# A change to a kernel

A Trainium2 kernel in raw Bass. Each change is traced through the code before it is run; then its result is given, and at the end why.

## The inputs

From the reference program:

~~~python
D_MODEL = 1024
BATCH = 1
SEQ = 1024
DEPTH = 1
BRANCH_WIDTH = D_MODEL // 2
N_BRANCH = 3
FOX_HEAD_DIM = 64
FOX_HEADS = BRANCH_WIDTH // FOX_HEAD_DIM
FOX_BLOCK = 128
FOX_FORGET_BIAS = 2.0
ML_HEADS = 4
ML_DV = BRANCH_WIDTH // ML_HEADS
ML_DQK = ML_DV // 2
ML_CONV = 4
ML_CHUNK = 128
HG_HEADS = 4
HG_DV = BRANCH_WIDTH // HG_HEADS
HG_DK = 128
HG_CHUNK = 64
N_EXPERTS = 64
N_GROUPS = 8
TOPK_GROUPS = 4
TOP_K = 8
D_FF_EXPERT = D_MODEL // 4
D_FF_SHARED = D_MODEL // 4
ROUTE_SCALE = 2.5
MOE_BLOCK = 256
EPS = 1e-6
IN_SPLITS = (
    FOX_HEADS * FOX_HEAD_DIM, FOX_HEADS * FOX_HEAD_DIM, FOX_HEADS * FOX_HEAD_DIM, FOX_HEADS,
    2 * ML_HEADS * ML_DQK, ML_HEADS * ML_DV, ML_HEADS, ML_HEADS, ML_HEADS * ML_DV,
    HG_HEADS * HG_DK, HG_HEADS * HG_DK, HG_HEADS * HG_DV, HG_HEADS * HG_DV,
    N_BRANCH * D_MODEL,
)
kernel_name = "hybrid_fox_mlstm_hgrn2_moe_adaln"
_drawn_inputs = setup_inputs
def setup_inputs(seed: int = 0) -> dict:
    key = jax.random.key(seed)
    ks = jax.random.split(key, 32)
    f32 = jnp.float32
    D = D_MODEL
    def nrm(k, shape, scale):
        return jax.random.normal(k, shape, f32) * scale
    return {
        "x": nrm(ks[0], (BATCH, SEQ, D), 1.0),
        "c": nrm(ks[1], (BATCH, D), 1.0),
        "ada_w": nrm(ks[2], (DEPTH, D, 6 * D), 0.5 * D ** -0.5),
        "ada_b": nrm(ks[3], (DEPTH, 6 * D), 0.02),
        "norm1_g": 1.0 + nrm(ks[4], (DEPTH, D), 0.05),
        "norm2_g": 1.0 + nrm(ks[5], (DEPTH, D), 0.05),
        "w_in": nrm(ks[6], (DEPTH, D, D_IN), D ** -0.5),
        "fox_bf": FOX_FORGET_BIAS + nrm(ks[7], (DEPTH, FOX_HEADS), 0.5),
        "fox_q_g": 1.0 + nrm(ks[8], (DEPTH, FOX_HEAD_DIM), 0.05),
        "fox_k_g": 1.0 + nrm(ks[9], (DEPTH, FOX_HEAD_DIM), 0.05),
        "mlstm_conv": nrm(ks[10], (DEPTH, ML_CONV, 2 * ML_HEADS * ML_DQK), ML_CONV ** -0.5),
        "mlstm_bi": nrm(ks[11], (DEPTH, ML_HEADS), 0.1),
        "mlstm_bf": jnp.linspace(3.0, 6.0, ML_HEADS, dtype=f32)[None, :] + nrm(ks[12], (DEPTH, ML_HEADS), 0.1),
        "mlstm_norm_g": 1.0 + nrm(ks[13], (DEPTH, ML_HEADS * ML_DV), 0.05),
        "hgrn_lower_bounds": nrm(ks[14], (DEPTH, HG_HEADS * HG_DK), 0.1),
        "hgrn_norm_g": 1.0 + nrm(ks[15], (DEPTH, HG_HEADS * HG_DV), 0.05),
        "w_branch": nrm(ks[16], (DEPTH, N_BRANCH, BRANCH_WIDTH, D), BRANCH_WIDTH ** -0.5),
        "w_out": nrm(ks[17], (DEPTH, D, D), D ** -0.5),
        "router_w": nrm(ks[18], (DEPTH, D, N_EXPERTS), D ** -0.5),
        "router_bias": nrm(ks[19], (DEPTH, N_EXPERTS), 0.01),
        "exp_w1": nrm(ks[20], (DEPTH, N_EXPERTS, D, D_FF_EXPERT), D ** -0.5),
        "exp_w3": nrm(ks[21], (DEPTH, N_EXPERTS, D, D_FF_EXPERT), D ** -0.5),
        "exp_w2": nrm(ks[22], (DEPTH, N_EXPERTS, D_FF_EXPERT, D), D_FF_EXPERT ** -0.5),
        "sh_w1": nrm(ks[23], (DEPTH, D, D_FF_SHARED), D ** -0.5),
        "sh_w3": nrm(ks[24], (DEPTH, D, D_FF_SHARED), D ** -0.5),
        "sh_w2": nrm(ks[25], (DEPTH, D_FF_SHARED, D), D_FF_SHARED ** -0.5),
    }
def setup_inputs(seed=0):
    import zlib
    import numpy as np
    out = dict(_drawn_inputs(seed))
    spreads = {}
    factors = {'fox_q_g': 5.725,
     'fox_k_g': 4.974,
     'mlstm_bi': 8.0,
     'mlstm_norm_g': 4.455,
     'hgrn_norm_g': 3.579}
    for name, (base, spread) in spreads.items():
        noise = np.random.default_rng([zlib.crc32(name.encode()), seed]).standard_normal(out[name].shape)
        drawn = base * np.exp(spread * noise) if base else spread * noise
        out[name] = jnp.asarray(drawn.astype(out[name].dtype))
    for name, factor in factors.items():
        out[name] = (out[name] * factor).astype(out[name].dtype)
    return out
~~~

## The kernel

This version passes the check below. Parts that the changes do not touch are left out, as marked.

~~~python
from contextlib import ExitStack
import concourse.bass as bass
from concourse import mybir
F32 = mybir.dt.float32
I32 = mybir.dt.int32
U32 = mybir.dt.uint32
BF16 = mybir.dt.bfloat16
ALU = mybir.AluOpType
ACT = mybir.ActivationFunctionType
AX = mybir.AxisListType
P = 128
BW = 512
EPS = 1e-6
NEG = -1.0e30
FAR = 2048
HALF = 64
WIDE = 256
def layer_kernel(nc, a, out):
    T, D = a["x"].shape[1:]
    NT, KD = T // P, D // P
# ... lines 21 to 23 left out
    MV = W // MH
    MQ = MV // 2
    HH = W // P
    TAPS = a["mlstm_conv"].shape[1]
    NE = a["router_w"].shape[2]
    NG, TOPG, TOPK, ROUTE = 8, 4, 8, 2.5
    GE = NE // NG
    FF = a["exp_w1"].shape[3]
    FK = FF // P
    assert a["x"].shape[0] == 1 and a["w_in"].shape[0] == 1
    assert W == BW and MH * MQ * 2 == BW and 2 * FF == BW and D == 2 * BW and NT == 8 and KD == 8
    w_in = a["w_in"][0]
    y_out = out[0]
    widths = [W, W, W, FH, 2 * MH * MQ, W, MH, MH, W, W, W, W, W, 3 * D]
    names = ["fq", "fk", "fv", "ff", "mqk", "mv", "mi", "mf", "mo", "hf", "hq", "hi", "hg", "gates"]
    col = {n: sum(widths[:j]) for j, n in enumerate(names)}
    ctx = ExitStack()
    with ctx:
        sb = lambda name, shape, dt=F32: ctx.enter_context(nc.sbuf_tensor(name, shape, dt))
        sem = lambda name: ctx.enter_context(nc.semaphore(name))
# ... lines 44 to 48 left out
        h2_d = dram("h2_d", [T, D])
        mod_d = dram("mod_d", [4, D])
        list_d = dram("list_d", [P * NE * NT, 2])
        psum = ctx.enter_context(nc.psum_tensor("psum", [P, 8, BW], F32))
        bank = lambda b: psum[:, b, :]
        banks = lambda b, n, **kw: psum[:, b:b + n, :].rearrange("p b n -> p (b n)")
        HT_N, RING_N = KD * T, 3 * 8 * BW
        mem = sb("mem", [P, HT_N + RING_N + 27648])
        hT = mem[:, 0:HT_N].rearrange("p (k t) -> p k t", k=KD)
        ring = mem[:, HT_N:HT_N + RING_N].rearrange("p (a b n) -> p a b n", a=3, b=8)
        work = mem[:, HT_N + RING_N:HT_N + RING_N + 27648]
        ident = sb("ident", [P, P])
# ... lines 61 to 66 left out
        vcol = sb("vcol", [P, 88])
# ... lines 68 to 76 left out
        stat = sb("stat", [P, 64])
# ... lines 78 to 81 left out
        def view(at, *shape):
            n = 1
            for s in shape:
                n *= s
            v = work[:, at:at + n]
            if len(shape) == 2:
                v = v.rearrange("p (a b) -> p a b", b=shape[1])
# ... lines 89 to 95 stand in the diff
        eqf = view(24800, P)
        tokI = view(25000, NT).bitcast(I32)
        qT, kT, vf = view(0, 4, T), view(4096, 4, T), view(8192, NT, W)
        pl = [[view(12288 + 1024 * (2 * j + z), T) for z in range(2)] for j in range(2)]
# ... lines 100 to 129 left out
        xin = [view(12288 + 1024 * j, D) for j in range(2)]
        g1b, a2b, b2b = (view(at, D) for at in (25600, 15360, 16384))
        g2b = view(10368, D)
        x2 = [view(at, D) for at in (18432, 19456, 25600, 26624, 14336)]
        h2 = [view(20480 + 1024 * j, D) for j in range(2)]
        rwt = view(23680, KD, NE)
        shw2 = [view(17408, D), view(22528, D)]
# ... lines 137 to 158 left out
        UP_N, DOWN_N = 2 * KD * FF, FK * D
# ... lines 160 to 165 left out
        xg = [[view(12288, D), view(13312, D)], [view(20480, D), view(9248, D)]]
        xgT = view(14336, KD, 2 * P)
        ob = [[view(18432, D), view(19456, D)], [view(7168, D), view(21504, D)]]
# ... lines 169 to 180 left out
        NADA, NLATE = 4, 4 * D // (BW // 2)
# ... lines 182 to 184 left out
        place = {b: n for n, b in enumerate(order)}
# ... lines 186 to 212 left out
        whole, sem = sem, lambda name: early.enter_context(nc.semaphore(name))
        s_x = [sem(f"s_x{i}") for i in range(2)]
        s_ada3 = sem("s_ada3")
        s_wsm, s_vec, s_ring = sem("s_wsm"), sem("s_vec"), [whole(f"s_ring{i}") for i in range(3)]
        s_iota, s_pconst, s_dconst = sem("s_iota"), sem("s_pconst"), sem("s_dconst")
        s_dve, s_act, s_pool = whole("s_dve"), whole("s_act"), whole("s_pool")
# ... lines 219 to 226 stand in the diff
        s_rd = whole("s_rd")
        s_pj, s_ev = sem("s_pj"), sem("s_ev")
        s_st = [sem(f"s_st{i}") for i in range(4)]
        s_qn, s_qt, s_qe = sem("s_qn"), sem("s_qt"), sem("s_qe")
# ... lines 231 to 243 left out
        sem = whole
# ... lines 245 to 261 left out
        e_Ta, e_Tb, e_xTa, e_xTb, e_H, e_si, e_hid, e_hT, e_hc, e_O, e_ob = (
            two(n) for n in ("Ta", "Tb", "xTa", "xTb", "H", "si", "hid", "hT", "hc", "O", "ob"))
# ... lines 264 to 268 left out
        class Chain:
            def __init__(self, eng, s):
                self.eng, self.s, self.n = eng, s, 0
            def __call__(self, ins):
                self.n += 1
                ins.then_inc(self.s, 1)
                self.eng.wait_ge(self.s, self.n)
        def block_ready(eng, b):
            if b == ("ada", 3):
                eng.wait_ge(s_ada3, 16)
                return
            n = sum(NDMA.get(f"{k}{j}", 1) for k, j in order[place[b] % 3:place[b] + 1:3])
            eng.wait_ge(s_ring[place[b] % 3], 16 * n)
        def block_done(eng, b):
# ... lines 283 to 285 left out
            elif kind == "w":
                eng.wait_ge(s_pj, 8 * (j + 1))
            elif kind == "wb":
# ... lines 289 to 294 left out
        def rms_scale(link, ss, width, out_):
            v, n = nc.vector, ss.shape[1]
            x, y, z = (newton[:, j, 0:n] for j in range(3))
            link(v.tensor_scalar(x, ss, 1.0 / width, EPS, ALU.mult, ALU.add))
            link(v.tensor_scalar(y.bitcast(I32), x.bitcast(I32), -0.5, float(0x5F3759DF), ALU.mult, ALU.add))
            for step in range(3):
                link(v.tensor_tensor(z, y, y, ALU.mult))
                link(v.scalar_tensor_tensor(out=z, in0=z, scalar=-0.5, in1=x, op0=ALU.mult, op1=ALU.mult))
                link(v.scalar_tensor_tensor(out=out_ if step == 2 else y, in0=z, scalar=1.5, in1=y, op0=ALU.add, op1=ALU.mult))
        def rms_one(link, ss, width, out_):
# ... lines 305 to 308 left out
            for step, scale in enumerate((1.0, -2.0, 16.0)):
                link(v.tensor_scalar(z, y, y, x, ALU.mult, ALU.mult))
                link(v.scalar_tensor_tensor(out=out_ if step == 2 else y, in0=z, scalar=-3.0 * scale * scale, in1=y,
# ... lines 312 to 329 left out
        def _(sp):
# ... lines 331 to 336 left out
            for n in range(2):
                sp.dma_start(xs[:, 4 * n:4 * n + 4, :],
# ... lines 339 to 341 left out
            def load_block(n):
                kind, j = order[n]
                if n >= 3:
                    block_done(sp, order[n - 3])
                dst = ring[:, n % 3]
                if kind == "ada":
                    src = ada_columns_of(j)
# ... lines 349 to 354 stand in the diff
                elif kind == "wo":
                    src = a["w_out"][0][:, BW * j:BW * (j + 1)].rearrange("(k p) n -> p k n", p=P)
                else:
                    sp.dma_start(dst[:, :, 0:FF], a["sh_w1"][0].rearrange("(p k) f -> p k f", k=KD)).then_inc(s_ring[n % 3], 16)
                    src, dst = a["sh_w3"][0].rearrange("(p k) f -> p k f", k=KD), dst[:, :, FF:2 * FF]
                sp.dma_start(dst, src).then_inc(s_ring[n % 3], 16)
# ... lines 361 to 371 left out
            for dst, name in ((gq, "fox_q_g"), (gk, "fox_k_g"), (gml, "mlstm_norm_g"), (ghg, "hgrn_norm_g")):
                sp.dma_start(dst[:, :], a[name].partition_broadcast(P).rearrange("b o n -> b (o n)")).then_inc(s_nd, 16)
# ... lines 374 to 437 left out
        def _(pool):
# ... lines 439 to 443 left out
            link(g.memset(ident[:, :], 0.0))
            link(g.memset(ones[:, :], 1.0))
            link(g.memset(foxmask[:, :], 0.0))
            g.affine_select(out=ident[:, :], in_=ident[:, :], compare_op=ALU.not_equal, fill=1.0, base=0,
# ... lines 448 to 546 left out
            def load_mod(dst, n, s):
                g.dma_start(dst, mod_d[n:n + 1, :].partition_broadcast(P).rearrange("b o d -> b (o d)")).then_inc(s, 16)
            pool.wait_ge(h_S, 8 * HH)
            for n in range(48):
                br, j, half = n // 16, n // 2 % 8, n % 2
# ... lines 552 to 589 left out
            pool.sem_inc(e_clear, 1)
# ... lines 591 to 626 left out
            pool.sem_inc(e_go, 1)
# ... lines 628 to 634 left out
            pool.sem_inc(e_go, 1)
# ... lines 636 to 639 left out
            def fetch_ahead(it, q):
# ... lines 641 to 643 left out
                with pool.If(n_3 > 0):
                    pool.wait_ge(e_Tb[0], now)
                    pool.wait_ge(e_idx, now)
                    pool.sem_inc(e_go, 1)
# ... lines 648 to 650 left out
            def add_rows(n, p, weighed):
                added.wait(e_sc)
                pool.sem_inc(e_go, 1)
                added.up()
                with pool.If(n > HALF):
                    with pool.If(n > P):
# ... lines 657 to 659 left out
                        pool.sem_inc(e_go, 1)
# ... lines 661 to 667 left out
                    pool.sem_inc(e_go, 1)
                    scatter(ob[0][p], put[:, p, 0:1], P).then_inc(e_sc, 16)
                with pool.Else():
                    pool.wait_ge(e_ob[0], weighed)
                    pool.sem_inc(e_go, 1)
# ... lines 673 to 689 left out
            pool.sem_inc(e_go, 1)
        @block.tensor
        def _(pe):
            t = nc.tensor
            def ada_products(j):
                block_ready(pe, ("ada", j))
                if j == 0:
                    pe.wait_ge(s_cond, 1)
                if j >= 2:
                    pe.wait_ge(s_part, j - 1)
                w = slot(("ada", j))
                for k in range(KD):
                    mm = t.matmul(psum[64 * (k % 2):64 * (k % 2) + 64, 4 + j % 2, :], condp[:, k, :], w[:, k, :],
                                  start=(k < 2), stop=(k >= KD - 2))
# ... lines 704 to 710 stand in the diff
                                  start=True, stop=True)
                mm.then_inc(s_mod, 1)
            def late_columns(b):
                pe.wait_ge(s_late, b + 1)
                for c in range(2):
                    mm = t.matmul(psum[:, 7, 256 + 2 * b + c:257 + 2 * b + c], late[b % 2][:, c * P:(c + 1) * P], ones[:, 0:1],
                                  start=True, stop=True)
                mm.then_inc(s_mod, 1)
# ... lines 719 to 731 stand in the diff
                        l, r = w[:, k, (v // 2) * P:(v // 2 + 1) * P], hT[:, k, (v % 2) * BW:(v % 2 + 1) * BW]
                    else:
                        l, r = hT[:, k, v * P:(v + 1) * P], w[:, k, :]
# ... lines 735 to 764 stand in the diff
                                      start=(k == 0), stop=(k == KD - 1))
                mm.then_inc(s_rows, 1)
            def turn_qk(u):
                pe.wait_ge(s_qn, u + 1)
                if u >= 1:
                    pe.wait_ge(s_qe, u)
# ... lines 771 to 778 stand in the diff
                    pe.wait_ge(s_zr, 3)
                if u >= 10:
                    turn_qk(u - 10)
                if u == 18:
                    pe.wait_ge(s_mf, 1)
                    for q in range(4):
                        for i in range(NT):
                            mm = t.transpose(psum[:, 5, (q * NT + i) * MH:(q * NT + i + 1) * MH],
                                             R[[5, 6, 8, 9][q]][0:MH, i * P:(i + 1) * P], ident[0:MH, 0:MH])
                    mm.then_inc(s_mct, 1)
            pe.wait_ge(s_mcc, 1)
            pe.wait_ge(s_modc, NADA)
# ... lines 791 to 793 left out
            def fill(n):
                for _ in range(n):
                    project_half(*next(half_units))
# ... lines 797 to 809 left out
            def turn_p(n, z, hd):
# ... lines 811 to 814 left out
                for s in range(4 * z, min(4 * z + 4, fox_place(n)[1] + 1)):
                    mm = t.transpose(psum[:, 6, (s % 4) * P:(s % 4 + 1) * P], pl[n % 2][hd][:, s * P:(s + 1) * P], ident[:, :])
# ... lines 817 to 854 left out
            pe.wait_ge(s_modc, NADA + 2)
            t.transpose(psum[0:32, 6, 0:P], mod[:, 16:48], ident[:, :]).then_inc(s_mct, 1)
            def turn4(b, src, s):
                for j in range(4):
                    mm = t.transpose(psum[:, b, j * P:(j + 1) * P], src[:, j * P:(j + 1) * P], ident[:, :])
                mm.then_inc(s, 1)
            def ml_scores(c):
# ... lines 862 to 866 left out
                for j in range(2):
                    t.transpose(psum[:, 3, j * P:(j + 1) * P], mqkT[:, 2 + j, c * P:(c + 1) * P], ident[:, :])
# ... lines 869 to 955 left out
            for n in range(48):
                br, j, half = n // 16, n // 2 % 8, n % 2
# ... lines 958 to 969 left out
            def out_half(i, half):
                if i == 0:
                    block_ready(pe, ("wo", half))
                    pe.wait_ge(s_wo, half + 1)
# ... lines 974 to 1075 left out
            t.transpose(psum[0:NE, 6, 0:P], absent, ident[:, :]).then_inc(s_ts, 1)
# ... lines 1077 to 1080 left out
            t.transpose(psum[:, 6, P:P + NE], absent_t.rearrange("e w p -> e (w p)"), ident[0:NE, 0:NE]).then_inc(s_ts, 1)
# ... lines 1082 to 1091 left out
            for x in (*e_H, *e_hT, *e_O, e_Ta[1], e_Tb[1]):
                pe.sem_inc(x, 1)
# ... lines 1094 to 1140 left out
            def up_second(n, h, r, before):
# ... lines 1142 to 1144 left out
                pe.sem_inc(e_go, 1)
# ... lines 1146 to 1157 left out
            def down(j, p, half):
                for k in range(FK):
                    mm = t.matmul(bank(out_bank[j] + half), hidT[p][:, k, P * j:P * (j + 1)], w2[p][:, k, half * BW:(half + 1) * BW],
                                  start=(k == 0), stop=(k == FK - 1))
                return mm
            def down_half(j, p, k):
                for half in range(2):
                    mm = t.matmul(psum[HALF * half:HALF * (half + 1), out_bank[j] + half, :], hidT[p][:, k, P * j:P * j + HALF],
                                  w2[p][:, k, half * BW:(half + 1) * BW], start=(k == 0), stop=(k == FK - 1))
# ... lines 1167 to 1197 left out
            def turn_tile(j):
                for f in range(FK):
                    mm = t.transpose(psum[:, 5, (FK * j + f) * P:(FK * j + f + 1) * P], hid[j][:, f * P:(f + 1) * P], ident[:, :])
                mm.then_inc(e_hT[j], 1)
            def turn_half_tile(j):
                t.transpose(psum[:, 5, FK * j * P:(FK * j + 1) * P], hid[j][:, 0:P], ident[:, :]).then_inc(e_hT[j], 1)
# ... lines 1204 to 1226 left out
            pe.sem_inc(e_go, 1)
            def pe_item(it, h, r):
# ... lines 1229 to 1231 left out
                with pe.If(n > 0):
                    pe.wait_ge(e_xTa[0], now)
                    with pe.If(h > 0):
                        pe.wait_ge(e_w[2 + r], 32 * (it + 1))
                        pe.sem_inc(e_go, 1)
                    with pe.Else():
                        pe.wait_ge(e_w[r], 32 * (it + 1))
                        pe.sem_inc(e_go, 1)
# ... lines 1240 to 1272 left out
        @block.scalar
        def _(act):
            s = nc.scalar
            link = Chain(act, s_act)
# ... lines 1277 to 1288 stand in the diff
            for j in range(4):
                act.wait_ge(s_adm, j + 1)
# ... lines 1291 to 1304 stand in the diff
                scale_x(7, half).then_inc(s_hA, 1)
            def gate_logs():
                for n, (z, o, h) in enumerate(((R[0], R[1], FH), (R[4], R[3], MH))):
                    act.wait_ge(s_lr, n + 1)
                    link(s.activation(o[0:h, :], z[0:h, :], ACT.Abs))
                    link(s.activation(o[0:h, :], o[0:h, :], ACT.Exp, scale=-1.0))
                    s.activation(o[0:h, :], o[0:h, :], ACT.Ln, bias=1.0).then_inc(s_er, 1)
            def gate_exps():
                act.wait_ge(s_mr, 2)
                s.activation(R[6][0:MH, :], R[6][0:MH, :], ACT.Exp)
                s.activation(R[8][0:MH, :], R[8][0:MH, :], ACT.Exp, scale=-1.0)
                s.activation(R[1][0:MH, 0:NT], R[1][0:MH, 0:NT], ACT.Exp)
                s.activation(R[9][0:MH, :], R[9][0:MH, :], ACT.Exp).then_inc(s_mf, 1)
            def evacuate(u):
                act.wait_ge(s_pj, u + 1)
                if u < 8:
                    dst = vf[:, u, :]
                elif u < U_B:
                    if u >= 10:
                        act.wait_ge(s_qn, u - 9)
                    dst = raw[u % 2]
                else:
                    dst = stg[u % 4]
                    if u >= U_B + 4:
                        act.wait_ge(s_st[(u - U_B) % 4], 16 * ((u - U_B) // 4))
                s.activation(dst, bank(unit_bank(u)), ACT.Copy).then_inc(s_ev, 1)
            def copy_qk(u):
                act.wait_ge(s_qt, u + 1)
                dst, i = (qT, kT)[u // 8], u % 8
                s.activation(dst[:, :, i * P:(i + 1) * P], bank(4).rearrange("p (j n) -> p j n", j=4), ACT.Copy).then_inc(s_qe, 1)
            for u in range(U_B + 2):
# ... lines 1336 to 1342 left out
                if u == 18:
                    act.wait_ge(s_mct, 1)
                    s.activation(mcol[:, :, :, :].rearrange("p q i h -> p (q i h)"), psum[:, 5, 0:4 * NT * MH], ACT.Copy).then_inc(s_mcc, 1)
# ... lines 1346 to 1351 left out
            def fox_exp(n, hd):
# ... lines 1353 to 1355 left out
                s.activation(x, x, ACT.Exp, bias=stat[:, 16 + c:17 + c], accum_out=stat[:, 20 + c:21 + c]).then_inc(s_fe, 1)
            def fox_turned(n, z, hd):
                N = min(4, fox_place(n)[1] + 1 - 4 * z)
                act.wait_ge(s_T, 2 * (fox_count[n] + z) + hd + 1)
                s.activation(pT[hd][:, 4 * z:4 * z + N, :].rearrange("p s n -> p (s n)"), psum[:, 6, 0:N * P], ACT.Copy).then_inc(s_pT, 1)
# ... lines 1361 to 1363 left out
            for n in range(FSTEPS):
# ... lines 1365 to 1380 left out
                s.activation(yTf[:, j, i * P:(i + 1) * P], psum[:, 7, 0:P], ACT.Copy).then_inc(s_y, 1)
            for j in range(4):
# ... lines 1383 to 1386 left out
                else:
                    link(s.activation(mqkT[:, j, :], mqkT[:, j, :], ACT.Silu))
                    s.activation(mqkT[:, j, :], mqkT[:, j, :], ACT.Copy, scale=MQ ** -0.5).then_inc(s_sil, 1)
# ... lines 1390 to 1393 left out
            s.activation(foxmask[0:32, :], rows2, ACT.Copy).then_inc(s_mcc, 1)
            s.activation(foxmask[32:64, :].rearrange("j (k m) -> j k m", k=KD), rows2.rearrange("j (m k) -> j k m", k=KD), ACT.Copy).then_inc(s_mcc, 1)
# ... lines 1396 to 1398 left out
            def ml_inter(c):
# ... lines 1400 to 1402 left out
                for h in range(MH):
                    o = (h // 2) * (MV + 1)
                    ins = s.activation(mnum[:, h, :], psum[:, (4, 7)[h % 2], o:o + MV + 1], ACT.Copy, scale=mcol[:, 1, c, h:h + 1])
                ins.then_inc(m_in, 1)
            def ml_turned(c):
                act.wait_ge(m_yt, c + 1)
                s.activation(yTm[:, :, c * P:(c + 1) * P], bank(5).rearrange("p (j n) -> p j n", j=4), ACT.Copy).then_inc(m_yc, 1)
# ... lines 1410 to 1416 left out
            def head_gate(h):
                z = hln[h]
                link(s.activation(z, hz, ACT.Abs))
                link(s.activation(z, z, ACT.Exp, scale=-1.0))
# ... lines 1421 to 1427 left out
            for h in range(HH):
# ... lines 1429 to 1444 left out
                for step in range(12):
# ... lines 1446 to 1449 left out
                    if step == 8:
                        act.wait_ge(h_kt, h + 1)
                        s.activation(hkT, psum[:, 4:6, :].rearrange("p b n -> p (b n)"), ACT.Copy).then_inc(h_kc, 1)
                act.wait_ge(h_yt, h + 1)
                s.activation(yTh[:, h, :], psum[:, 6:8, :].rearrange("p b n -> p (b n)"), ACT.Copy).then_inc(h_yc, 1)
# ... lines 1455 to 1458 left out
            def squares(i):
# ... lines 1460 to 1462 left out
                s.activation(h2[i % 2], x2[i % 5], ACT.Square, accum_out=stat[:, 32 + i:33 + i]).then_inc(s_sq, 1)
            def rows_copy(i):
                act.wait_ge(s_h2t, i + 1)
                s.activation(h2T[:, :, i * P:(i + 1) * P], psum[:, 4:6, :].rearrange("p b (k n) -> p (b k) n", k=4), ACT.Copy).then_inc(s_h2c, 1)
# ... lines 1467 to 1471 left out
            def shared_silu(i):
# ... lines 1473 to 1475 left out
                s.activation(sgm, bank(up_bank(i))[:, 0:FF], ACT.Silu).then_inc(s_si, 1)
            def shared_copy(i):
# ... lines 1478 to 1480 left out
                s.activation(shT.rearrange("p k n -> p (k n)"), psum[:, 3, 0:FF], ACT.Copy).then_inc(s_hc, 1)
# ... lines 1482 to 1500 left out
            def rows_turned(j, half):
                s.activation(xgT[:, 4 * half:4 * half + 4, P * j:P * (j + 1)], bank(2 * j + half).rearrange("p (k n) -> p k n", n=P),
                             ACT.Copy).then_inc((e_xTa, e_xTb)[half][j], 1)
            def silu(j):
                s.activation(sg[:, j, :], bank(4 + j)[:, 0:FF], ACT.Silu).then_inc(e_si[j], 1)
            def hidden_turned(j, p, n):
                s.activation(hidT[p][:, :, P * j:P * j + n], psum[:, 5, FF * j:FF * j + 2 * n].rearrange("p (f n) -> p f n", f=FK), ACT.Copy).then_inc(e_hc[j], 1)
# ... lines 1508 to 1510 left out
            for x in (*e_xTa, *e_xTb, *e_si, *e_hc):
                act.sem_inc(x, 1)
# ... lines 1513 to 1570 left out
        def _(dve):
            v = nc.vector
            link = Chain(dve, s_dve)
            dve.wait_ge(s_iota, 3)
            v.tensor_copy(col_i[:, :], tI)
            v.tensor_copy(tok[:, :], tokI)
            v.tensor_scalar(dump[:, :], sI[:, 0:1], float(T), None, ALU.add)
# ... lines 1578 to 1595 stand in the diff
                v.tensor_tensor(mod[:, c:c + 4], psum[:, 7, c:c + 4], vcol[:, c:c + 4], ALU.add).then_inc(s_modc, 1)
            def scale_columns(lo):
                v.scalar_tensor_tensor(out=a1[:, lo:lo + 4], in0=mod[:, 8 + lo:12 + lo], scalar=1.0, in1=vcol[:, 48 + lo:52 + lo],
                                       op0=ALU.add, op1=ALU.mult).then_inc(s_a1, 1)
            def scale_x(k, half):
                x = hT[:, k, half * BW:(half + 1) * BW]
                return v.tensor_scalar(x, x, a1[:, k:k + 1], mod[:, k:k + 1], ALU.mult, ALU.add)
            def late_sums(b):
                dve.wait_ge(s_ada, 16 * (b + 1))
                if b >= 2:
                    dve.wait_ge(s_mod, NADA + b - 1)
                y = late[b % 2]
                c = lambda k: vcol[:, 64 + k:65 + k]
                link(v.tensor_scalar(y, adax[:, 0, :], c(0), None, ALU.mult))
                for k in range(1, KD):
                    ins = v.scalar_tensor_tensor(out=y, in0=adax[:, k, :], scalar=c(k), in1=y, op0=ALU.mult, op1=ALU.add)
                    if k < KD - 1:
                        link(ins)
                ins.then_inc(s_late, 1)
# ... lines 1615 to 1630 stand in the diff
            scale_columns(4)
            dve.wait_ge(s_a1, 2)
            for half in range(2):
                for k in range(4, 7):
                    ins = scale_x(k, half)
                ins.then_inc(s_hD, 1)
            dve.wait_ge(s_cond, 1)
            v.tensor_copy(vcol[:, 64:72].unsqueeze(2), condp[:, :, 0:1]).then_inc(s_vc, 1)
# ... lines 1639 to 1647 left out
            dve.sem_inc(s_lr, 2)
# ... lines 1649 to 1673 left out
            dve.sem_inc(s_mr, 2)
            def normalise(u):
# ... lines 1676 to 1682 left out
                link(v.tensor_reduce(stat[:, 24:24 + FH], sqb.rearrange("p (h d) -> p h d", d=FD), AX.X, ALU.add))
                rms_scale(link, stat[:, 24:24 + FH], FD, stat[:, 24:24 + FH])
                link(v.tensor_tensor(y3, x3, stat[:, 24:24 + FH].unsqueeze(2).to_broadcast([P, FH, FD]), ALU.mult))
# ... lines 1686 to 1688 left out
            def fox_max(n, hd):
# ... lines 1690 to 1697 left out
                m = lambda z: stat[:, 40 + 2 * hd + z:41 + 2 * hd + z]
                for z in range(fox_chunks(n)):
# ... lines 1700 to 1702 left out
                    ins = v.tensor_tensor_reduce(p[:, c0:c1], psum[:, 2 + 2 * (q % 2) + hd, 0:c1 - c0], nb[:, c0:c1], 1.0, -3.0e38,
                                                 ALU.add, ALU.max, m(z))
                link(ins)
                v.tensor_scalar(stat[:, 16 + c:17 + c], m(0), m(fox_chunks(n) - 1), -1.0, ALU.max, ALU.mult).then_inc(s_pl, 1)
            def fox_normalise(n, hd):
                N, c = P * (fox_place(n)[1] + 1), 2 * (n % 2) + hd
                dve.wait_ge(s_fe, 2 * n + hd + 1)
                link(v.reciprocal(stat[:, 44 + hd:45 + hd], stat[:, 20 + c:21 + c]))
                x = pl[n % 2][hd][:, 0:N]
                v.tensor_scalar(x, x, stat[:, 44 + hd:45 + hd], None, ALU.mult).then_inc(s_p, 1)
            dve.wait_ge(s_vc, 2)
# ... lines 1714 to 1720 left out
            dve.wait_ge(s_mod, NADA + NLATE)
            v.tensor_tensor(mod[:, 16:48], psum[:, 7, 256:288], vcol[:, 16:48], ALU.add).then_inc(s_modc, 1)
            dve.wait_ge(s_modc, NADA + 1)
            dve.wait_ge(s_y, FSTEPS)
            link(v.scalar_tensor_tensor(out=mod[:, 32:40], in0=mod[:, 32:40], scalar=1.0, in1=vcol[:, 56:64], op0=ALU.add, op1=ALU.mult))
            v.tensor_scalar(mod[:, 32:40], mod[:, 32:40], 1.0 / RMS_ONE, None, ALU.mult).then_inc(s_modc, 1)
            dve.wait_ge(s_pad, 2)
            for j in range(4):
                dve.wait_ge(s_cin[j % 2], 16 * (j // 2 + 1))
                tap = lambda w: vcol[:, 72 + 4 * w + j:73 + 4 * w + j]
                x, y = conv_in[j % 2], mqkT[:, j, :]
                link(v.tensor_scalar(y, x[:, 0:T], tap(0), None, ALU.mult))
                for w in range(1, TAPS):
                    ins = v.scalar_tensor_tensor(out=y, in0=x[:, w:w + T], scalar=tap(w), in1=y, op0=ALU.mult, op1=ALU.add)
                    if w < TAPS - 1:
                        link(ins)
                ins.then_inc(s_cv, 1)
# ... lines 1738 to 1745 left out
            for c in range(NT):
# ... lines 1747 to 1750 left out
                for b in range(2):
                    ins = v.tensor_tensor(msc[:, b::2, :], psum[:, (4, 7)[b], 0:2 * P].rearrange("p (j n) -> p j n", j=2), mw[:, b::2, :], ALU.mult)
                ins.then_inc(m_sc, 1)
# ... lines 1754 to 1759 left out
                for h in range(MH):
                    b, j = MQ * (h % 2), h // 2
                    ins = v.scalar_tensor_tensor(out=mC[b:b + MQ, j, :], in0=mC[b:b + MQ, j, :], scalar=mdec[b:b + MQ, h, c:c + 1],
                                                 in1=psum[b:b + MQ, 3, j * M1:(j + 1) * M1], op0=ALU.mult, op1=ALU.add)
                ins.then_inc(m_st, 1)
                dve.wait_ge(m_in, c + 1)
                for j in range(2):
                    ins = v.tensor_tensor(mnum[:, 2 * j:2 * j + 2, :], mnum[:, 2 * j:2 * j + 2, :],
                                          psum[:, 5 + j, 0:2 * M1].rearrange("p (h n) -> p h n", h=2), ALU.add)
                ins.then_inc(m_num, 1)
# ... lines 1770 to 1789 left out
            for h in range(HH):
# ... lines 1791 to 1793 left out
                for c in range(NT):
                    ins = v.tensor_tensor_scan(out=ha[:, c * P:(c + 1) * P], data0=ones[:, :], data1=hqe[:, c * P:(c + 1) * P],
                                               initial=0.0, op0=ALU.mult, op1=ALU.add)
                ins.then_inc(h_a, 1)
# ... lines 1798 to 1816 left out
                def take(l):
# ... lines 1818 to 1820 left out
                    ins = v.copy_predicated(c8(hsc), levels[:, l, :].unsqueeze(1).to_broadcast([P, NT, P]),
                                            psum[:, b0:b0 + 2, :].rearrange("p b (c n) -> p (b c) n", c=4))
                    ins.then_inc(h_sc, 1)
# ... lines 1824 to 1834 left out
                for l in range(1, 8):
# ... lines 1836 to 1842 left out
                    else:
                        take(6)
                        link(v.tensor_copy(stat[:, 60:61], ones[:, 0:1]))
                        dve.sem_inc(h_qk, 1)
# ... lines 1847 to 1852 left out
                for c in range(NT - 1):
                    ins = v.scalar_tensor_tensor(out=hst[:, (c + 1) * P:(c + 2) * P], in0=hst[:, c * P:(c + 1) * P],
# ... lines 1855 to 1858 left out
                ins.then_inc(h_st, 1)
# ... lines 1860 to 1868 left out
            def scale_out(half, k):
# ... lines 1870 to 1873 left out
                ins = v.tensor_tensor(w, w, g1b[:, half * BW:(half + 1) * BW], ALU.mult)
                if k == KD - 1:
                    ins.then_inc(s_wo, 1)
            dve.wait_ge(s_pj, NU)
            for n in range(48):
                br, j, half = n // 16, n // 2 % 8, n % 2
                dst = hT[:, j, half * BW:(half + 1) * BW]
                dve.wait_ge(s_gs, n + 1)
                dve.wait_ge(s_br, n + 1)
                if br == 0:
                    v.tensor_tensor(dst, gt[n % 3], bank(n % 3), ALU.mult).then_inc(s_pr, 1)
                else:
                    v.tensor_tensor(prod[n % 2], gt[n % 3], bank(n % 3), ALU.mult).then_inc(s_pr, 1)
                    dve.wait_ge(s_pr, n + 1)
                    v.tensor_tensor(dst, dst, prod[n % 2], ALU.add).then_inc(s_mg, 1)
# ... lines 1889 to 1895 left out
            for i in range(NT):
                ins = v.tensor_scalar(pay[:, i, :, 0:1].rearrange("p k o -> p (k o)"), tok[:, i:i + 1].to_broadcast([P, TOPK]), float(FAR), None, ALU.add)
            link(ins)
            dve.wait_ge(s_ls, 16)
            def residual(i):
# ... lines 1901 to 1917 left out
                if i == 0:
                    dve.wait_ge(s_w2, 16 * FK)
                    dve.wait_ge(s_gm, 32)
                    for k in range(FK):
                        ins = v.tensor_tensor(shw2[k], shw2[k], g2b, ALU.mult)
                    ins.then_inc(s_wo, 1)
            def choose(i):
                dve.wait_ge(s_sg, i + 1)
                link(v.tensor_tensor(cho, sco, rbias, ALU.add))
                for g in range(NG):
                    ins = v.max(m8[:, g, :], cho[:, g * GE:(g + 1) * GE])
# ... lines 1929 to 1952 left out
                dve.sem_inc(s_sel, 1)
# ... lines 1954 to 1957 left out
            def slots(i):
                dve.wait_ge(s_pos, i + 1)
                link(v.scalar_tensor_tensor(out=at8, in0=psum[:, 7, 0:NE], scalar=float(NE * NT), in1=col8, op0=ALU.mult, op1=ALU.add))
                dve.sem_inc(s_pm, 1)
# ... lines 1962 to 1972 left out
            def shared_hidden(i):
# ... lines 1974 to 1976 left out
                v.tensor_tensor(shh, sgm, bank(up_bank(i))[:, FF:2 * FF], ALU.mult).then_inc(s_hd, 1)
# ... lines 1978 to 2012 left out
            def absent_any():
# ... lines 2014 to 2016 left out
                for w in range(2):
                    ins = v.tensor_scalar(absent_t[:, w, :], own[:, 1 - w, :], 0.0, stat[0:NE, 1:2], ALU.is_equal, ALU.mult)
                link(ins)
                for w in range(2):
                    ins = v.tensor_tensor(absent_t[:, w, :], absent_t[:, w, :], own[:, 1 - w, :], ALU.add)
                ins.then_inc(s_tp, 1)
# ... lines 2023 to 2066 left out
            def weigh_half_out(j, q, p):
                v.scalar_tensor_tensor(out=ob[j][p][0:HALF, 0:BW], in0=psum[0:HALF, out_bank[j], :], scalar=lst[0:HALF, q, j:j + 1],
                                       in1=g2b[0:HALF, 0:BW], op0=ALU.mult, op1=ALU.mult)
                v.scalar_tensor_tensor(out=ob[j][p][0:HALF, BW:D], in0=psum[HALF:P, out_bank[j] + 1, :], scalar=lst2[HALF:P, q, j:j + 1],
                                       in1=g2b[HALF:P, BW:D], op0=ALU.mult, op1=ALU.mult).then_inc(e_ob[j], 1)
# ... lines 2072 to 2074 left out
            for x, n in ((e_hid[0], 1), (e_hid[1], 1), (e_ob[0], 2), (e_ob[1], 1), (e_red, 1), (e_idx, 1)):
                dve.sem_inc(x, n)
# ... lines 2077 to 2085 left out
            def hidden(j):
                v.tensor_tensor(hid[j], sg[:, j, :], bank(4 + j)[:, FF:2 * FF], ALU.mult).then_inc(e_hid[j], 1)
# ... lines 2088 to 2164 left out
~~~

## The check

Each version is built for the chip and then run in the instruction-level simulator with its race detector on. The run must end, and the outputs must be finite and agree with the reference within bounds. A version can fail by a data race, a semaphore race, a deadlock, NaN or inf, wrong values, a read of memory that it has not written, or a refusal by the build. The simulator fills memory that was never written with NaN and refuses most reads of bytes that still belong to an earlier tile.

## Change 1, to the kernel above

~~~diff
--- before.py
+++ after.py
@@ -89,7 +89,8 @@
             if len(shape) == 3:
                 v = v.rearrange("p (a b c) -> p a b c", b=shape[1], c=shape[2])
             return v
-        xs, xn = view(0, NT, D), view(8192, NT, D)
+        xs, xsq = view(0, NT, D), view(8192, NT, D)
+        rdiag = view(20480, NT, P)
         R = [view(12288 + 1024 * j, T) for j in range(10)]
         vrow = view(24000, P)
         sI, tI, xI, shI = (view(24200 + 128 * j, P).bitcast(I32) for j in range(4))
@@ -219,8 +220,8 @@
         s_vt, s_vc, s_cond = sem("s_vt"), sem("s_vc"), sem("s_cond")
         s_ada, s_part = whole("s_ada"), sem("s_part")
         s_mod, s_modc, s_a1 = sem("s_mod"), sem("s_modc"), sem("s_a1")
-        s_ss, s_rs, s_xn, s_xa, s_xt, s_xea, s_xed, s_hA, s_hD = (
-            sem(n) for n in ("s_ss", "s_rs", "s_xn", "s_xa", "s_xt", "s_xea", "s_xed", "s_hA", "s_hD"))
+        s_ss, s_w0, s_dg, s_xt, s_xea, s_xed, s_hA, s_hD = (
+            sem(n) for n in ("s_ss", "s_w0", "s_dg", "s_xt", "s_xea", "s_xed", "s_hA", "s_hD"))
         s_adm, s_late = sem("s_adm"), sem("s_late")
         s_rows, s_zr, s_lr, s_er = (sem(n) for n in ("s_rows", "s_zr", "s_lr", "s_er"))
         s_fr, s_mr, s_mf, s_mct, s_mcc, s_nd = (sem(n) for n in ("s_fr", "s_mr", "s_mf", "s_mct", "s_mcc", "s_nd"))
@@ -349,6 +350,9 @@
                 elif kind == "w":
                     c0 = col[TBLOCKS[j]] if j < 10 else col["gates"] + BW * (j - 10)
                     src = w_in[:, c0:c0 + BW].rearrange("(k p) n -> p k n", p=P)
+                    if j == 0:
+                        sp.dma_start(dst[:, 0:KD // 2, :], src[:, 0:KD // 2, :]).then_inc(s_w0, 16)
+                        dst, src = dst[:, KD // 2:KD, :], src[:, KD // 2:KD, :]
                 elif kind == "wb":
                     src = a["w_branch"][0, j].rearrange("(k p) n -> p k n", p=P)
                     dst = flat(dst).rearrange("p (k n) -> p k n", k=4)
@@ -704,7 +708,7 @@
                 mm.then_inc(s_adm, 1)
             def ada_columns(j):
                 pe.wait_ge(s_part, j + 1)
-                if j >= 1:
+                if j in (1, 2):
                     pe.wait_ge(s_modc, j)
                 for c in range(4):
                     mm = t.matmul(psum[:, 7, 4 * ADA[j] + c:4 * ADA[j] + c + 1], part[j % 2][:, c * P:(c + 1) * P], ones[:, 0:1],
@@ -719,13 +723,18 @@
             def project_half(u, z):
                 q, v = divmod(u, 8)
                 if z == 0:
-                    if v == 0:
+                    if u == 0:
+                        pe.wait_ge(s_w0, 16)
+                        pe.wait_ge(s_hA, 1)
+                        pe.wait_ge(s_hD, 1)
+                    elif v == 0:
                         block_ready(pe, ("w", q))
-                    if u in (0, 4):
-                        pe.wait_ge(s_hA, u // 4 + 1)
-                        pe.wait_ge(s_hD, u // 4 + 1)
                     if u >= 3:
                         pe.wait_ge(s_ev, bank_free(u))
+                elif u in (0, 4):
+                    block_ready(pe, ("w", 0))
+                    pe.wait_ge(s_hA, u // 4 + 3)
+                    pe.wait_ge(s_hD, u // 4 + 3)
                 w = slot(("w", q))
                 for k in range(z * KD // 2, (z + 1) * KD // 2):
                     if q in TRANSPOSED:
@@ -735,30 +744,36 @@
                     mm = t.matmul(bank(unit_bank(u)), l, r, start=(k == 0), stop=(k == KD - 1))
                 if z == 1:
                     mm.then_inc(s_pj, 1)
-            def project(u):
-                project_half(u, 0)
-                project_half(u, 1)
             pe.wait_ge(s_vec, 16 * 5)
             pe.wait_ge(s_pconst, 4)
             t.transpose(psum[:, 6, 0:88], vrow[0:88, :], ident[0:88, 0:88]).then_inc(s_vt, 1)
             def turn_x(i):
-                pe.wait_ge((s_xn, s_xa)[i % 2], i // 2 + 1)
+                pe.wait_ge(s_dg, i + 1)
                 if i >= 2:
                     pe.wait_ge(s_xea, i - 1)
                     pe.wait_ge(s_xed, i - 1)
                 for k in range(KD):
-                    mm = t.transpose(psum[:, 2 * (i % 2) + k // 4, (k % 4) * P:(k % 4 + 1) * P],
-                                     xn[:, i, k * P:(k + 1) * P], ident[:, :])
+                    mm = t.matmul(psum[:, 2 * (i % 2) + k // 4, (k % 4) * P:(k % 4 + 1) * P],
+                                  xs[:, i, k * P:(k + 1) * P], rdiag[:, i, :], start=True, stop=True)
                 mm.then_inc(s_xt, 1)
-            for j, rows_x in enumerate(((0, 1), (2, 3), (4, 5, 6, 7), ())):
-                ada_products(j)
-                for i in rows_x:
-                    turn_x(i)
-                ada_columns(j)
+            for i in range(4):
+                turn_x(i)
+            ada_products(0)
+            turn_x(4)
+            turn_x(5)
+            ada_columns(0)
+            ada_products(1)
+            turn_x(6)
+            turn_x(7)
+            ada_columns(1)
+            ada_products(2)
+            ada_products(3)
+            ada_columns(2)
+            ada_columns(3)
             def gate_rows():
                 pe.wait_ge(s_wsm, 48)
-                pe.wait_ge(s_hA, 2)
-                pe.wait_ge(s_hD, 2)
+                pe.wait_ge(s_hA, 4)
+                pe.wait_ge(s_hD, 4)
                 for half in range(2):
                     for k in range(KD):
                         mm = t.matmul(psum[0:96, 4 + half, :], wsm[:, k, :], hT[:, k, half * BW:(half + 1) * BW],
@@ -771,8 +786,12 @@
                 for j in range(4):
                     mm = t.transpose(psum[:, 4, j * P:(j + 1) * P], qn[u % 2][:, j * P:(j + 1) * P], ident[:, :])
                 mm.then_inc(s_qt, 1)
+            for u in range(3):
+                project_half(u, 0)
             for u in range(U_B + 2):
-                project(u)
+                if u >= 3:
+                    project_half(u, 0)
+                project_half(u, 1)
                 if u == 1:
                     gate_rows()
                 if u == 10:
@@ -1277,12 +1296,20 @@
             act.wait_ge(s_vc, 1)
             act.wait_ge(s_pconst, 6)
             s.activation(condp[:, :, 0:1], vcol[:, 64:72].unsqueeze(2), ACT.Silu).then_inc(s_cond, 1)
-            for i in range(NT):
+            def square_x(i):
                 act.wait_ge(s_x[i // 4], 16)
-                s.activation(xn[:, i, :], xs[:, i, :], ACT.Square, accum_out=stat[:, i:i + 1]).then_inc(s_ss, 1)
-            act.wait_ge(s_rs, 1)
-            for i in range(1, NT, 2):
-                s.activation(xn[:, i, :], xs[:, i, :], ACT.Copy, scale=stat[:, 8 + i:9 + i]).then_inc(s_xa, 1)
+                s.activation(xsq[:, i, :], xs[:, i, :], ACT.Square, accum_out=stat[:, i:i + 1]).then_inc(s_ss, 1)
+            def copy_x(i):
+                act.wait_ge(s_xt, i + 1)
+                s.activation(hT[:, 0:4, i * P:(i + 1) * P], bank(2 * (i % 2)).rearrange("p (k n) -> p k n", k=4), ACT.Copy).then_inc(s_xea, 1)
+            for i in range(6):
+                square_x(i)
+            copy_x(0)
+            square_x(6)
+            copy_x(1)
+            square_x(7)
+            copy_x(2)
+            copy_x(3)
             def scale_x(k, half):
                 x = hT[:, k, half * BW:(half + 1) * BW]
                 return s.activation(x, x, ACT.Identity, bias=mod[:, k:k + 1], scale=a1[:, k:k + 1])
@@ -1291,14 +1318,14 @@
                 if j >= 2:
                     act.wait_ge(s_mod, j - 1)
                 s.activation(part[j % 2], bank(4 + j % 2), ACT.Copy).then_inc(s_part, 1)
-                for i in ((0, 1), (2, 3), (4, 5, 6, 7), ())[j]:
-                    act.wait_ge(s_xt, i + 1)
-                    s.activation(hT[:, 0:4, i * P:(i + 1) * P], bank(2 * (i % 2)).rearrange("p (k n) -> p k n", k=4), ACT.Copy).then_inc(s_xea, 1)
-                if j == 2:
+                if j < 2:
+                    copy_x(2 * j + 4)
+                    copy_x(2 * j + 5)
+                if j == 1:
                     act.wait_ge(s_a1, 1)
                     act.wait_ge(s_xea, NT)
-                    scale_x(3, 0)
-                    scale_x(3, 1)
+                    scale_x(3, 0).then_inc(s_hA, 1)
+                    scale_x(3, 1).then_inc(s_hA, 1)
             act.wait_ge(s_a1, 2)
             act.wait_ge(s_xed, NT)
             for half in range(2):
@@ -1578,18 +1605,22 @@
             link(v.tensor_tensor(xI, sI, tI, ALU.bitwise_xor))
             dve.wait_ge(s_pconst, 4)
             for l in range(7):
+                if l == 1:
+                    dve.wait_ge(s_vt, 1)
+                    v.tensor_copy(vcol[:, :], psum[:, 6, 0:88]).then_inc(s_vc, 1)
                 link(v.tensor_scalar(shI, xI, l, None, ALU.logical_shift_right))
                 link(v.tensor_scalar(eqf, shI, 1.0, None, ALU.is_equal))
                 link(v.tensor_tensor(levels[:, l, :], eqf, upper[:, :], ALU.mult))
             v.tensor_copy(levels[:, 7, :], ident[:, :]).then_inc(s_dconst, 1)
-            dve.wait_ge(s_vt, 1)
-            v.tensor_copy(vcol[:, :], psum[:, 6, 0:88]).then_inc(s_vc, 1)
+            def diagonals(half):
+                dve.wait_ge(s_ss, 4 * half + 4)
+                rms_scale(link, stat[:, 4 * half:4 * half + 4], D, stat[:, 8 + 4 * half:12 + 4 * half])
+                for i in range(4 * half, 4 * half + 4):
+                    v.tensor_scalar(rdiag[:, i, :], ident[:, :], stat[:, 8 + i:9 + i], None, ALU.mult).then_inc(s_dg, 1)
             dve.wait_ge(s_vc, 1)
-            dve.wait_ge(s_ss, NT)
-            rms_scale(link, stat[:, 0:NT], D, stat[:, 8:8 + NT])
-            dve.sem_inc(s_rs, 1)
-            for i in range(0, NT, 2):
-                v.tensor_scalar(xn[:, i, :], xs[:, i, :], stat[:, 8 + i:9 + i], None, ALU.mult).then_inc(s_xn, 1)
+            diagonals(0)
+            def mod_columns(j):
+                dve.wait_ge(s_mod, (1, 2, 4, 4)[j])
             def mod_columns(j):
                 dve.wait_ge(s_mod, j + 1)
                 c = 4 * ADA[j]
@@ -1615,16 +1646,18 @@
             for i in range(NT):
                 dve.wait_ge(s_xt, i + 1)
                 v.tensor_copy(hT[:, 4:8, i * P:(i + 1) * P], bank(2 * (i % 2) + 1).rearrange("p (k n) -> p k n", k=4)).then_inc(s_xed, 1)
-                if i in (3, 5):
-                    mod_columns((i - 3) // 2)
-                if i == 5:
-                    dve.wait_ge(s_modc, 2)
-                    scale_columns(0)
+                if i == 3:
+                    diagonals(1)
+                if i in (5, 7):
+                    mod_columns((i - 5) // 2)
+            dve.wait_ge(s_modc, 2)
+            scale_columns(0)
             dve.wait_ge(s_a1, 1)
             dve.wait_ge(s_xea, NT)
-            for k in range(3):
-                for half in range(2):
-                    scale_x(k, half)
+            for half in range(2):
+                for k in range(3):
+                    ins = scale_x(k, half)
+                ins.then_inc(s_hD, 1)
             mod_columns(2)
             mod_columns(3)
             dve.wait_ge(s_modc, 4)
~~~

### Trace

1. Hunks in order.
 - Views: `xn` becomes `xsq` (8192..16383). New `rdiag` sits at 20480..21503.
 - Semaphores: `s_rs`, `s_xn`, `s_xa` go; `s_w0`, `s_dg` come.
 - SP: block `("w", 0)` loads as two DMAs, the first on `s_w0`, the second on `s_ring`.
 - PE `ada_columns`: the `s_modc` wait now applies only for `j in (1, 2)`.
 - PE `project_half`: waits are split between z = 0 and z = 1, with new `s_hA`/`s_hD` counts.
 - PE `turn_x`: a matmul of `xs` with `rdiag`, waiting on `s_dg`; new order of products, turns and columns; `gate_rows` waits for 4 and 4.
 - PE unit loop: units 0..2 run z = 0 first.
 - ACT: `square_x` and `copy_x` interleaved; `scale_x(3, half)` now increments `s_hA` and moves to j == 1.
 - DVE: the `vcol` copy moves into the level loop; `diagonals`; a two-line `mod_columns` is added before the old one; evacuation loop reordered; `s_hD` gains two increments.

2. `rdiag` overlaps `R[8]` (12288 + 8192 = 20480). `R` is filled after `gate_rows`, which waits for `s_hA` and `s_hD` at 4. Those follow all eight evacuations, hence all eight `s_xt`, so PE has finished reading `rdiag`. Other views near 20480 in that phase stand in omitted lines and are not judged.

3. W0 load: `dst[:, 0:4, :]` on `s_w0`, `dst[:, 4:8, :]` through the common last line on `s_ring`. `block_ready` takes `NDMA.get(..., 1)` for w0, still one ring DMA if w0 has no entry. Unit 0 z = 0 waits `s_w0` 16 and reads k 0..3; z = 1 calls `block_ready(pe, ("w", 0))` and reads k 4..7. Each half is covered by its own full count of 16.

4. `turn_x` values: out = lhsT.T @ rhs, with `xs[:, i, k*P:(k+1)*P]` stationary (tokens by features) and a diagonal of token scales moving. The result is features by tokens, each token scaled: a transpose and normalisation in one. Both operands are SBUF fp32, and the output is 128 columns of one bank. Each `start=True` clears flags, not data, and nothing accumulates afterwards.

5. Does the startup order deadlock? ACT runs squares 0..5, so `s_ss` reaches 4 and `diagonals(0)` gives `s_dg` 1..4. PE turns 0 and 1; `turn_x(2)` waits `s_xea` 1 and `s_xed` 1, given by `copy_x(0)` and DVE trip 0. Square 6, `copy_x(1)` and square 7 bring `s_ss` to 8. DVE after trip 3 runs `diagonals(1)`, `s_dg` 8. PE does `ada_products(0)`, then turn 4 (`s_xea` 3, `s_xed` 3) and turn 5 (4, 4). ACT ends `copy_x(3)`, takes `s_adm` 1, writes part 0, and copies 4 and 5.

6. Continuing: `ada_columns(0)` needs `s_part` 1, then products 1. Turns 6 and 7 need 5 and 6 evacuations, and DVE trips 4 and 5 supply theirs. `mod_columns(0)` after trip 5 waits `s_mod` 1, already issued. `ada_columns(1)` needs `s_part` 2 and `s_modc` 1. ACT's copies 6 and 7 follow part 1; then `s_a1` 1 needs `s_modc` 2, from `mod_columns(1)` after trip 7. Nothing in that chain waits back on ACT's `s_a1` stop, so it advances.

7. Counts of `s_hA`: two from `scale_x(3, ·)`, two from k = 7, total 4. `s_hD`: two from k 0..2, two from k 4..6. Unit 0 z = 0 waits 1 and 1 (half 0, k 0..3); z = 1 waits 3 and 3 (half 0, k 4..7). Unit 4 z = 0 reads half 1, k 0..3, needing 2 and 2, already implied by the 3s. Unit 4 z = 1 waits 4 and 4. The first `s_hA` follows `s_xea` 8, and the first `s_hD` follows all DVE evacuations, so banks 0..3 are drained before the early projections reuse them.

8. `mod_columns`. The result reads:
 `def mod_columns(j): dve.wait_ge(s_mod, (1, 2, 4, 4)[j])`
 followed at once by
 `def mod_columns(j): dve.wait_ge(s_mod, j + 1)` with the body.
 The second definition rebinds the name, so the first is never called. The effective waits are 1, 2, 3, 4. For j = 2 the wait is 3, not 4.

9. Is that enough now? PE ends its startup with `ada_products(2)`, `ada_products(3)`, `ada_columns(2)`, `ada_columns(3)`. `ada_columns(2)` waits `s_part` 3 and `s_modc` 2, issues four matmuls into bank 7, and raises `s_mod` to 3. `ada_columns(3)` waits only `s_part` 4; the old `if j >= 1: pe.wait_ge(s_modc, j)` would have demanded `s_modc` 3. It then writes four more columns of bank 7 on all 128 partitions.

10. DVE's `mod_columns(2)` passes at `s_mod` 3 and executes `v.tensor_tensor(mod[:, c:c + 4], psum[:, 7, c:c + 4], ...)`, reading bank 7 on all quadrants. Could `s_part` 4 order the two? ACT's j = 3 trip waits `s_adm` 4 and `s_mod` 2, then writes part 1. Neither depends on DVE's third `s_modc`. PE already has products 3 issued before columns 2, so `s_part` 4 may arrive before or just after `s_mod` 3. No edge leads from the DVE read to the PE write, nor from the last PE write to this read.

11. The columns differ, but the Trainium skill's PSUM page states that two engines on one bank and quadrant collide whichever addresses they touch, a TensorE write against a VectorE read included, and that guarding must be by bank. The j = 0 and j = 1 reads remain guarded by `s_modc` 1 and 2; j = 3 reads after `s_mod` 4. Only j = 2 is open.

12. Remaining places: the moved `vcol` copy waits `s_vt` 1, and PE's transpose needs only `s_vec` and `s_pconst`, so no cycle. `stat` columns 8..15 are written through linked steps before `rdiag` reads them. `late_columns` writes bank 7 only after `s_late`, which in the printed DVE order follows `mod_columns(3)`.

13. Forecast: waits and values elsewhere hold. The unordered pair in bank 7, PE's `ada_columns(3)` against DVE's `mod_columns(2)`, should be reported as a data race of the bank-conflict kind. The residual doubt is that timing keeps the two apart in the simulated run.

Verdict before the run: it fails with a data race (chance of passing: 10 in 100).

### Result

The version failed with a data race.

~~~text
PsumBankConflict: PSUM bank conflict (core 0): DVE READ(psum) and the earlier PE WRITE(psum) both use PSUM bank 7, partitions 0-31, and nothing orders them: the earlier instruction is PE instruction #113 and engine DVE is only synchronized with PE instructions through #109.
Prior Instruction I-2281 :  PE Matmult out=[dt.float32@psum_set+3599:[[4096, 128], [1, 1]]] in=[dt.float32@ones_set:[[128, 128], [1, 1]], dt.float32@mem_set+48000:[[48128, 128], [1, 128]]] start_tensor_calc=True stop_tensor_calc=True tile_size=(128, 128) tile_position=(0, 0)  update:S[s_mod]++1
Current Instruction I-9073 : DVE TensorTensor wait:S[s_mod]>=3 out=[dt.float32@mod_set+4:[[48, 128], [1, 4]]] in=[dt.float32@psum_set+3588:[[4096, 128], [1, 4]], dt.float32@vcol_set+4:[[88, 128], [1, 4]]] op=AluOpType.add  update:S[s_modc]++1
~~~

## Trying a fix

Steps 8 to 10 found it: DVE I-9073, `mod_columns(2)`, waits for `s_mod` 3, which covers PE through #109; PE #113, I-2281, is the fourth matmul of `ada_columns(3)`, also in bank 7. The shadowing definition must go, so that the body gets `(1, 2, 4, 4)[j]`.

~~~diff
--- before.py
+++ after.py
@@ -1622,6 +1622,4 @@
             def mod_columns(j):
                 dve.wait_ge(s_mod, (1, 2, 4, 4)[j])
-            def mod_columns(j):
-                dve.wait_ge(s_mod, j + 1)
                 c = 4 * ADA[j]
                 v.tensor_tensor(mod[:, c:c + 4], psum[:, 7, c:c + 4], vcol[:, c:c + 4], ALU.add).then_inc(s_modc, 1)
~~~

With `s_mod` at 4 the four matmuls of `ada_columns(3)` are complete before `mod_columns(2)` reads bank 7. The longer wait closes no cycle: `ada_columns(3)` needs `s_part` 4, and ACT's last part needs only `s_adm` 4 and `s_mod` 2. The next writes to bank 7 follow PE's wait for `s_modc` at `NADA`. The remaining risk is a fault in a left-out view or in the split projection, reached only after this point. Chance of passing: 90 in 100.

The patched version passed the check.

The run confirms that the patched order passes the check; the patched version was not run on a chip. The patch cures the fault: `mod_columns(2)` now waits until both last column groups are written, as the change's tuple intended. It leaves PE without the wait for `s_modc` 3, as change 1 does. Restoring that PE wait would be another place to mend, but only with `mod_columns(2)` waiting for `s_mod` 3: together with this patch's wait for 4, each engine would wait for the other, a deadlock. Passing does not prove each other hunk by itself.

## Why change 1 failed

The deciding rule is the Trainium skill's PSUM page: two engines on one bank and quadrant collide whatever the columns. Before the change, `if j >= 1: pe.wait_ge(s_modc, j)` held `ada_columns(3)` back until the third column read was complete, so a read that waited only for its own group was safe.

On a chip an overlap would raise `PSUM_COLLISION` and could corrupt the read; whether the timing overlaps is not run.

The trace in hindsight. The forecast was right. Steps 8 to 11 decided it, and they hold: the rebound name, the dropped wait, and the same bank with different columns.

Step 7 leaves out that units 1 and 2 also run z = 0 before the 3s, behind unit 0's waits of 1 and 1; they read half 0 too, so nothing breaks.

Step 2 left other views near 20480 to omitted lines, and step 3 left `NDMA` open; the patched version keeps both as they were and passes, which settles them for the check. The doubt in step 13 about timing is settled: the checker asks for an ordering, not an observed overlap.

To carry over. When a change drops a handshake before a PSUM write and moves the protection to the reader's wait, check that the reader's new wait is the code that actually runs, a later `def` of the same name included, and that it covers every write to the quadrants it reads in that bank that nothing else holds back, not only the columns read.
